# A change to a kernel

A Trainium2 kernel in Tile. Each change is traced through the code before it is run; then its result is given, and at the end why.

## The reference

~~~python
import jax, jax.numpy as jnp
from jax import lax
import numpy as np
D_MODEL = 1024
BATCH = 1
SEQ = 512
DEPTH = 1
D_MIX = D_MODEL
W_CONV = D_MIX // 2
W_LRU = D_MIX - W_CONV
N_CONV_GROUPS = 8
N_LRU_HEADS = 8
LRU_HEAD_DIM = W_LRU // N_LRU_HEADS
CONV_WIDTH = 31
LRU_CONV_WIDTH = 4
LRU_C = 8.0
D_FF = 2816
FFN_RES_SCALE = 0.5
RMS_EPS = 1e-6
LN_EPS = 1e-5
kernel_name = "macaron_conformer_conv_rglru_hybrid"
def rmsnorm(x, g):
    xf = x.astype(jnp.float32)
    y = xf * lax.rsqrt(jnp.mean(xf * xf, axis=-1, keepdims=True) + RMS_EPS)
    return (y * g.astype(jnp.float32)).astype(x.dtype)
def layernorm(x, g, b):
    xf = x.astype(jnp.float32)
    mu = jnp.mean(xf, axis=-1, keepdims=True)
    xc = xf - mu
    var = jnp.mean(xc * xc, axis=-1, keepdims=True)
    y = xc * lax.rsqrt(var + LN_EPS)
    return (y * g.astype(jnp.float32) + b.astype(jnp.float32)).astype(x.dtype)
def swiglu_ffn(x, w_gate, w_up, w_down):
    return (jax.nn.silu(x @ w_gate) * (x @ w_up)) @ w_down
def causal_depthwise_conv(x, w, b):
    k = w.shape[0]
    c = x.shape[-1]
    out = lax.conv_general_dilated(
        x, w[:, None, :].astype(x.dtype), window_strides=(1,), padding=[(k - 1, 0)],
        dimension_numbers=("NWC", "WIO", "NWC"), feature_group_count=c)
    return out + b.astype(x.dtype)
def block_diag_linear(x, w, b):
    bsz, s, _ = x.shape
    xh = x.reshape(bsz, s, N_LRU_HEADS, LRU_HEAD_DIM)
    y = jnp.einsum("bshi,hij->bshj", xh, w.astype(x.dtype))
    return y.reshape(bsz, s, W_LRU) + b.astype(x.dtype)
def rg_lru(x, w_a, b_a, w_x, b_x, lam):
    xf = x.astype(jnp.float32)
    r = jax.nn.sigmoid(block_diag_linear(x, w_a, b_a).astype(jnp.float32))
    i = jax.nn.sigmoid(block_diag_linear(x, w_x, b_x).astype(jnp.float32))
    log_a = -LRU_C * r * jax.nn.softplus(-lam.astype(jnp.float32))
    a = jnp.exp(log_a)
    mult = jnp.sqrt(-jnp.expm1(2.0 * log_a))
    bterm = mult * (i * xf)
    def combine(lhs, rhs):
        a1, b1 = lhs
        a2, b2 = rhs
        return a1 * a2, a2 * b1 + b2
    _, h = lax.associative_scan(combine, (a, bterm), axis=1)
    return h.astype(x.dtype)
def hybrid_mixer(h, w_in, conv_dw, conv_dw_bias, conv_ln_g, conv_ln_b,
                 lru_conv_w, lru_conv_b, lru_w_a, lru_b_a, lru_w_x, lru_b_x, lru_lambda, w_out):
    z = h @ w_in
    c_val, c_gate, r_x, r_gate = jnp.split(
        z, [W_CONV, 2 * W_CONV, 2 * W_CONV + W_LRU], axis=-1)
    u = c_val * jax.nn.sigmoid(c_gate)
    u = causal_depthwise_conv(u, conv_dw, conv_dw_bias)
    u = jax.nn.silu(layernorm(u, conv_ln_g, conv_ln_b))
    xr = causal_depthwise_conv(r_x, lru_conv_w, lru_conv_b)
    yr = rg_lru(xr, lru_w_a, lru_b_a, lru_w_x, lru_b_x, lru_lambda)
    yr = yr * jax.nn.gelu(r_gate, approximate=True)
    return jnp.concatenate([u, yr], axis=-1) @ w_out
def setup_inputs(seed: int = 0) -> dict:
    key = jax.random.key(seed)
    ks = jax.random.split(key, 32)
    f32 = jnp.float32
    nrm = lambda k, shape, scale: jax.random.normal(k, shape, f32) * scale
    gain = lambda k, n: 1.0 + 0.02 * jax.random.normal(k, (n,), f32)
    d_in = 2 * W_CONV + 2 * W_LRU
    u = jax.random.uniform(ks[20], (W_LRU,), f32, 0.9, 0.999)
    a0 = u ** (1.0 / LRU_C)
    lru_lambda = jnp.log(a0) - jnp.log1p(-a0)
    return {
        "x": jax.random.normal(ks[0], (BATCH, SEQ, D_MODEL), f32),
        "ffn1_norm": gain(ks[1], D_MODEL),
        "ffn1_w_gate": nrm(ks[2], (D_MODEL, D_FF), D_MODEL ** -0.5),
        "ffn1_w_up": nrm(ks[3], (D_MODEL, D_FF), D_MODEL ** -0.5),
        "ffn1_w_down": nrm(ks[4], (D_FF, D_MODEL), D_FF ** -0.5),
        "mix_norm": gain(ks[5], D_MODEL),
        "w_in": nrm(ks[6], (D_MODEL, d_in), D_MODEL ** -0.5),
        "conv_dw": nrm(ks[7], (CONV_WIDTH, W_CONV), CONV_WIDTH ** -0.5),
        "conv_dw_bias": nrm(ks[8], (W_CONV,), 0.02),
        "conv_ln_g": gain(ks[9], W_CONV),
        "conv_ln_b": nrm(ks[10], (W_CONV,), 0.02),
        "lru_conv_w": nrm(ks[11], (LRU_CONV_WIDTH, W_LRU), LRU_CONV_WIDTH ** -0.5),
        "lru_conv_b": nrm(ks[12], (W_LRU,), 0.02),
        "lru_w_a": nrm(ks[13], (N_LRU_HEADS, LRU_HEAD_DIM, LRU_HEAD_DIM), LRU_HEAD_DIM ** -0.5),
        "lru_b_a": nrm(ks[14], (W_LRU,), 0.02),
        "lru_w_x": nrm(ks[15], (N_LRU_HEADS, LRU_HEAD_DIM, LRU_HEAD_DIM), LRU_HEAD_DIM ** -0.5),
        "lru_b_x": nrm(ks[16], (W_LRU,), 0.02),
        "lru_lambda": lru_lambda,
        "w_out": nrm(ks[17], (D_MIX, D_MODEL), D_MIX ** -0.5),
        "ffn2_norm": gain(ks[18], D_MODEL),
        "ffn2_w_gate": nrm(ks[19], (D_MODEL, D_FF), D_MODEL ** -0.5),
        "ffn2_w_up": nrm(ks[21], (D_MODEL, D_FF), D_MODEL ** -0.5),
        "ffn2_w_down": nrm(ks[22], (D_FF, D_MODEL), D_FF ** -0.5),
        "final_norm": gain(ks[23], D_MODEL),
    }
def reference(x, ffn1_norm, ffn1_w_gate, ffn1_w_up, ffn1_w_down, mix_norm, w_in,
              conv_dw, conv_dw_bias, conv_ln_g, conv_ln_b, lru_conv_w, lru_conv_b,
              lru_w_a, lru_b_a, lru_w_x, lru_b_x, lru_lambda, w_out,
              ffn2_norm, ffn2_w_gate, ffn2_w_up, ffn2_w_down, final_norm):
    for _ in range(DEPTH):
        x = x + FFN_RES_SCALE * swiglu_ffn(rmsnorm(x, ffn1_norm), ffn1_w_gate, ffn1_w_up, ffn1_w_down)
        x = x + hybrid_mixer(rmsnorm(x, mix_norm), w_in, conv_dw, conv_dw_bias, conv_ln_g, conv_ln_b,
                             lru_conv_w, lru_conv_b, lru_w_a, lru_b_a, lru_w_x, lru_b_x,
                             lru_lambda, w_out)
        x = x + FFN_RES_SCALE * swiglu_ffn(rmsnorm(x, ffn2_norm), ffn2_w_gate, ffn2_w_up, ffn2_w_down)
    return rmsnorm(x, final_norm)
_drawn_inputs = setup_inputs
def setup_inputs(seed=0):
    import zlib
    import numpy as np
    out = dict(_drawn_inputs(seed))
    spreads = {}
    factors = {'ffn1_norm': 5.973,
     'mix_norm': 4.944,
     'conv_dw_bias': 30.064,
     'conv_ln_g': 50.944,
     'conv_ln_b': 56.488,
     'lru_b_a': 32.127,
     'lru_b_x': 23.253,
     'ffn2_norm': 8.0,
     'final_norm': 8.474,
     'lru_conv_b': 3.748}
    for name, (base, spread) in spreads.items():
        noise = np.random.default_rng([zlib.crc32(name.encode()), seed]).standard_normal(out[name].shape)
        drawn = base * np.exp(spread * noise) if base else spread * noise
        out[name] = __import__('jax').numpy.asarray(drawn.astype(out[name].dtype))
    for name, factor in factors.items():
        out[name] = (out[name] * factor).astype(out[name].dtype)
    return out
~~~

## The kernel

This version passes the check below. Parts that the changes do not touch are left out, as marked.

~~~python
from contextlib import ExitStack
import concourse.bass as bass
import concourse.tile as tile
from concourse import mybir
from concourse.masks import make_identity
from concourse._compat import with_exitstack
F32 = mybir.dt.float32
F32R = mybir.dt.float32r
AF = mybir.ActivationFunctionType
ALU = mybir.AluOpType
P = 128
D = 1024
KT = 8
# ... lines 14 to 26 stand in the diff
PR_LRU = 0
# ... lines 28 to 33 stand in the diff
A, B, ALL = (0, HT), (HT, HT), (0, T)
# ... lines 35 to 45 stand in the diff
    nc = tc.nc
    V, S, G, PE = nc.vector, nc.scalar, nc.gpsimd, nc.tensor
    cp = ctx.enter_context(tc.tile_pool(name="cp", bufs=1))
    wp = ctx.enter_context(tc.tile_pool(name="wp", bufs=4))
    sp = ctx.enter_context(tc.tile_pool(name="sp", bufs=2))
    pb = ctx.enter_context(tc.tile_pool(name="pb", bufs=8, space=bass.MemoryType.PSUM))
    dp = ctx.enter_context(tc.tile_pool(name="dp", bufs=1, space=bass.MemoryType.DRAM))
    uid = [0]
    def nm(s):
        uid[0] += 1
        return f"{s}_{uid[0]}"
    def const(shape, name, dt=F32):
        return cp.tile(shape, dt, name=name, tag=name)
    def bank(name):
        return pb.tile([P, T], F32, name=nm(name), tag="pb")
    def slot(shape, name, dt=F32):
        return sp.tile(shape, dt, name=nm(name), tag="act", bufs=ACT_BUFS)
    def two(name, dt=F32):
        return [slot([P, 2, T], name, dt) for _ in range(2)]
    xt = [const([P, D], f"xt{t}") for t in range(4)]
    neghalf = const([P, 1], "neghalf")
    lneps = const([P, 1], "lneps")
    nsp = const([P, 4], "nsp")
    h_hi = const([P, KT, T], "h_hi", F32R)
    h_lo = const([P, KT, T], "h_lo", F32R)
    ident = const([P, P], "ident")
    ones = const([P, P], "ones")
# ... lines 73 to 81 stand in the diff
    nc.sync.dma_start(xt[1], x[P:2 * P, :])
    def load_gain(i):
        g = sp.tile([P, D], F32, name=nm("gbc"), tag="gbc", bufs=1)
        nc.sync.dma_start(g, gains[i:i + 1, :].broadcast_to([P, D]))
        return g
    clock = {"pe": 0.0, "dve": 0.0, "pool": 0.0}
    chains, convs, pool_convs, sides, done = [], [], [], [], {}
    def dve(us):
        clock["dve"] = max(clock["dve"], clock["pe"] - 3.0) + us
    def step_chains():
        for c in list(chains):
            with tc.high_priority(offset=c[0]):
                if next(c[1], None) is None:
                    chains.remove(c)
    def step_convs():
        while convs and clock["dve"] < clock["pe"]:
            with tc.high_priority(offset=PR_CONV):
                us = next(convs[0], None)
# ... lines 100 to 103 left out
        while pool_convs and clock["pool"] < clock["pe"]:
            clock["pool"] = max(clock["pool"], clock["pe"] - 3.0)
            with tc.high_priority(offset=PR_CONV):
                us = next(pool_convs[0], None)
            if us is None:
                pool_convs.pop(0)
            else:
                clock["pool"] += us
    def step():
        step_chains()
        step_convs()
    def need(key):
        while key not in done:
            assert chains or convs or pool_convs, key
# ... lines 118 to 144 stand in the diff
            for s in u.slabs:
                if s not in first:
                    first[s] = i
                    order.append(s)
                last[s] = i
        put, live, used = [0, 0, 0], 0, 0
        for i, u in enumerate(units):
            while used < len(order) and first[order[used]] <= i:
                used += 1
            for stage in range(3):
                while put[stage] < min(used + AHEAD[stage], len(order)):
                    s = order[put[stage]]
# ... lines 157 to 166 stand in the diff
                        slab_lo(s)
                    put[stage] += 1
# ... lines 169 to 180 stand in the diff
                            sides.remove(g)
            if u.evac is not None:
                u.evac()
    def split_ahead(srcs, kept):
# ... lines 185 to 191 stand in the diff
            G.dma_start(dst[:, 1, :], lo.bitcast(F32))
            yield 1
    def mm_feat(ps, s, t0, n):
        hi = s.hi.rearrange("p (k f) -> p k f", k=KT)
        lo = s.lo.rearrange("p (k f) -> p k f", k=KT)
        for i, (w, h) in enumerate(((hi, h_hi), (hi, h_lo), (lo, h_hi))):
# ... lines 198 to 203 stand in the diff
        ss = sp.tile([P, 2], F32, name=nm("ss"), tag="ss", bufs=4)
        S.activation(xn, xt[t], AF.Square, scale=1.0 / 32.0, accum_out=ss[:, 0:1])
        ins = G.tensor_scalar_add(ss[:, 0:1], ss[:, 0:1], RMS_EPS)
        if not pinned[0]:
            tc.keep_in_program_order(ins)
        G.tensor_tensor(out=ss[:, 1:2], in0=ss[:, 0:1], in1=neghalf, op=ALU.pow)
        return xn, ss
    def norm_scale(t, xs, g):
        xn, ss = xs
        if not isinstance(g, list):
            V.scalar_tensor_tensor(out=xn, in0=xt[t], scalar=ss[:, 1:2], in1=g,
# ... lines 215 to 217 left out
        for oh in range(2):
            sl = slice(oh * 512, (oh + 1) * 512)
            V.scalar_tensor_tensor(out=xn[:, sl], in0=xt[t][:, sl], scalar=ss[:, 1:2],
                                   in1=g[oh], op0=ALU.mult, op1=ALU.mult)
    def transposed(t, xs):
        pts = []
        for hf in range(2):
            pt = bank("ptr").rearrange("p (a b) -> p a b", a=4)
            for k in range(4):
                ins = PE.transpose(pt[:, k, :], xs[0][:, (hf * 4 + k) * P:(hf * 4 + k + 1) * P],
                                   ident)
                if pinned[0]:
                    tc.keep_in_program_order(ins)
            dst = (slice(None), slice(hf * 4, hf * 4 + 4), slice(t * P, (t + 1) * P))
            S.copy(h_hi[dst], pt)
            pts.append((pt, dst))
        return pts
    def transposed_lo(pts):
# ... lines 236 to 242 stand in the diff
        yield 1
        for t, x_ in zip(ts, xs):
# ... lines 245 to 258 stand in the diff
            mm_feat(box[key][:, :n], s, t0, n)
        def gate_out(t0, n):
            box["s"] = sp.tile([P, T], F32, name=nm("sg"), tag="sg", bufs=2)
            S.activation(box["s"][:, :n], box["gate"][:, :n], AF.Silu)
        def up_out(t0, n):
            s, a = box["s"], acts[j]
            V.tensor_mul(s[:, :n], box["up"][:, :n], s[:, :n])
            S.copy(a[:, 0, t0:t0 + n], s[:, :n])
            V.tensor_sub(a[:, 1, t0:t0 + n], s[:, :n], a[:, 0, t0:t0 + n].bitcast(F32))
            dve(0.8 if n == 256 else 1.3)
        out_ = []
# ... lines 270 to 281 stand in the diff
        PE.matmul(ps, ahi, wlo, start=False, stop=False)
        PE.matmul(ps, alo, whi, start=False, stop=last)
    def add_res(t, oh, ps, scale):
        sl = xt[t][:, oh * 512:(oh + 1) * 512]
        V.scalar_tensor_tensor(out=sl, in0=ps, scalar=scale, in1=sl,
                               op0=ALU.mult, op1=ALU.add)
        dve(0.66)
    def cols(oh):
# ... lines 290 to 296 stand in the diff
                box["ps"] = [bank("pd") for _ in range(4)]
            for j in range(2):
# ... lines 299 to 314 stand in the diff
        def part(k, s, ts):
            if k == 0:
                for t in ts:
                    box[t] = [bank("pd") for _ in range(2)]
# ... lines 319 to 343 stand in the diff
            mm_feat(box[key][:, :n], s, t0, n)
        def gate_out(n):
# ... lines 346 to 352 stand in the diff
                    pool_convs.append(conv_pool(c))
                else:
                    convs.append(conv_dve(c))
        out_ = []
        for t0, n in parts:
            us = 5.44 * n / 512
            out_.append(Unit([sgt], us, lambda t0=t0, n=n: product("g", sgt, t0, n),
                             lambda n=n: gate_out(n)))
            out_.append(Unit([sv], us, lambda t0=t0, n=n: product("v", sv, t0, n),
                             lambda t0=t0, n=n: val_out(t0, n)))
        return out_
    cv, pm = {}, {}
    def conv_out(c):
        return cv.setdefault(c // 2, slot([P, 2, T], "cv"))[:, c % 2, :]
    def channel_sum(key, c, v):
        if key not in pm:
            pm[key] = [bank("pm"), 0]
        ps, n = pm[key]
        PE.matmul(ps, ones, v, start=n == 0, stop=n == 3)
        pm[key][1] += 1
    def conv_done(c):
        channel_sum("mean", c, conv_out(c))
        if pm["mean"][1] == 4:
            chains.append((PR_LN, layernorm()))
# ... lines 377 to 383 stand in the diff
            elif j == 1:
                V.tensor_scalar(out=to, in0=src, scalar1=par(c, P_DW + 1), scalar2=None,
                                op0=ALU.mult)
            else:
                V.scalar_tensor_tensor(out=o if j == TAPS - 2 else to, in0=src,
                                       scalar=par(c, P_DW + j), in1=to,
                                       op0=ALU.mult, op1=ALU.add)
            yield 0.66
        V.tensor_add(o, acc[0], o)
        yield 0.66
        conv_done(c)
    def conv_pool(c):
        acc, o = slot([P, 2, T], "ca"), conv_out(c)
        for j in range(0, TAPS, 2):
# ... lines 398 to 404 stand in the diff
                else:
                    S.activation(to[:, i, :], src, AF.Copy, scale=par(c, P_DW + j + i))
            if j:
                G.tensor_add(acc[:, :n, :], acc[:, :n, :], to[:, :n, :])
                yield 1.25 * n
        G.tensor_add(o, acc[:, 0, :], acc[:, 1, :])
        yield 1.25
        conv_done(c)
    def layernorm():
        mu = pm["mean"][0]
        sq = {}
        yield 1
# ... lines 417 to 430 left out
        hi, lo = two("uhi", F32R), two("ulo", F32R)
        half = [slice(0, HT), slice(HT, T)]
        for i, sl in enumerate(half):
# ... lines 434 to 441 left out
        for i, sl in enumerate(half):
            for c in range(4):
                v, o = conv_out(c)[:, sl], hi[c // 2][:, c % 2, sl]
                V.tensor_sub(lo[c // 2][:, c % 2, sl], v, o.bitcast(F32))
            dve(1.6)
        done["u"] = (hi, lo)
    lr = {}
    def rx_units():
        def product(c, s):
            if c == 0:
                lr["xr"] = two("xr")
            lr[c] = bank("pz")
            mm_feat(lr[c], s, 0, T)
# ... lines 455 to 464 stand in the diff
                chains.append((PR_LRU, lru()))
        out_ = []
        for c in range(4):
            s = Slab(split=ws_in[8 + c])
            out_.append(Unit([s], 5.44, lambda c=c, s=s: product(c, s), lambda c=c: evac(c)))
        return out_
    def rg_units():
        def product(c, s):
            if c == 0:
                lr["gl"] = two("gl")
            lr["g", c] = bank("pz")
            mm_feat(lr["g", c], s, 0, T)
        def evac(c):
            need("roots")
            tc.keep_in_program_order(
                S.activation(lr["gl"][c // 2][:, c % 2, :], lr["g", c], AF.Gelu_apprx_tanh))
            if c == 3:
                done["gl"] = True
        out_ = []
# ... lines 484 to 487 left out
    def lru():
        xr, r, i_, th = lr["xr"], two("r"), two("i"), two("th")
        for c in range(4):
            at = (slice(None), c % 2, slice(None))
# ... lines 492 to 501 left out
        for c in range(4):
            at = (slice(None), c % 2, slice(None))
            S.activation(th[c // 2][at], r[c // 2][at], AF.Tanh, scale=psp[:, c:c + 1])
        for c in range(4):
            at = (slice(None), c % 2, slice(None))
# ... lines 507 to 519 left out
        for _ in range(SCAN_LATER):
            yield 1
        for c in range(4):
            at = (slice(None), c % 2, slice(None))
            pin(V.tensor_tensor_scan(th[c // 2][at], r[c // 2][at], xr[c // 2][at],
                                     0.0, ALU.mult, ALU.add))
            dve(1.2)
        while "gl" not in done or convs:
            yield 1
        hi, lo = two("yhi", F32R), two("ylo", F32R)
        for q in range(2):
            pin(V.tensor_mul(th[q], th[q], lr["gl"][q]))
            S.copy(hi[q], th[q])
            V.tensor_sub(lo[q], th[q], hi[q].bitcast(F32))
            dve(2.4)
# ... lines 535 to 541 stand in the diff
            for t in ts if first else ():
                box[t] = [bank("po") for _ in range(2)]
            for t in ts:
                for oh in halves:
                    for c in cs:
                        at = (slice(None), c % 2, toks(t))
                        mm_tok(box[t][oh], hi[c // 2][at], lo[c // 2][at],
                               slabs[c].hi[:, cols(oh)], slabs[c].lo[:, cols(oh)],
                               first and c == 0, not first and c == 3)
        def fin(t, oh):
            add_res(t, oh, box[t][oh], 1.0)
            if oh:
                after(t)
# ... lines 555 to 558 left out
        out_ = [Unit(sy, 5.44, lambda t=t: part((t,), sy, "y", True)) for t in range(3)]
# ... lines 560 to 566 left out
    def softplus_consts():
        lam = ch[:, :, P_LAM]
        tt = sp.tile([P, 5, 4], F32, name="sc", tag="sc", bufs=1)
# ... lines 570 to 572 left out
        S.activation(e, e, AF.Exp, scale=-1.0)
# ... lines 574 to 581 left out
        V.scalar_tensor_tensor(out=q, in0=q, scalar=1.0, in1=s, op0=ALU.add, op1=ALU.mult)
        V.tensor_scalar_max(na, na, 0.0)
        V.scalar_tensor_tensor(out=q, in0=q, scalar=2.0, in1=na, op0=ALU.mult, op1=ALU.add)
        V.tensor_scalar_mul(psp, q, 8.0)
        V.tensor_scalar_mul(nsp, q, -8.0)
    row1 = sp.tile([1, P], F32, name="row1", tag="sg", bufs=2)
    V.memset(row1, 1.0)
    g1ps = [bank("g1") for _ in range(2)]
    for oh in range(2):
        PE.matmul(g1ps[oh], row1, grow[:, cols(oh)], start=True, stop=True)
    gains_of = {}
    G.memset(neghalf, -0.5)
    make_identity(nc, ident)
# ... lines 595 to 602 stand in the diff
            wv = w.rearrange("(c e) i j -> e i c j", e=2)
            nc.sync.dma_start(bd[0:64, i, :, 0:64], wv[0])
            nc.sync.dma_start(bd[64:128, i, :, 64:128], wv[1])
        softplus_consts()
        gains_of[2] = load_gain(1)
    def gain3():
        gains_of[3] = load_gain(2)
    def then(n):
        return lambda ts: chains.append(
            (PR_NORM, norm_chain(ts, gains_of[n], f"h{n}{ts[0] // 2}")))
    def do(fn):
        return [Unit([], 0.0, fn)]
    def wait(key):
        return do(lambda: need(key))
# ... lines 617 to 666 stand in the diff
    def final_norm(t):
        xn = slot([P, D], "xo")
        ss = sp.tile([P, 4], F32, name=nm("sf"), tag="ss", bufs=4)
        for oh in range(2):
            sl = cols(oh)
            add_res(t, oh, last["ps"][t][oh], 0.5)
            sq = sp.tile([P, 512], F32, name=nm("sqo"), tag="sg", bufs=2)
            S.activation(sq, xt[t][:, sl], AF.Square, scale=1.0 / 32.0,
                         accum_out=ss[:, oh:oh + 1])
            V.tensor_mul(xn[:, sl], xt[t][:, sl], last["g"][:, sl])
        G.tensor_scalar(out=ss[:, 2:3], in0=ss[:, 0:1], scalar1=ss[:, 1:2], scalar2=RMS_EPS,
                        op0=ALU.add, op1=ALU.add)
        G.tensor_tensor(out=ss[:, 3:4], in0=ss[:, 2:3], in1=neghalf, op=ALU.pow)
        for oh in range(2):
            sl = cols(oh)
            if oh == 0:
                V.tensor_scalar_mul(xn[:, sl], xn[:, sl], ss[:, 3:4])
                nc.sync.dma_start(out[t * P:(t + 1) * P, sl], xn[:, sl])
            else:
                S.mul(xn[:, sl], xn[:, sl], ss[:, 3:4])
# ... lines 687 to 697 stand in the diff
def kernel(**inputs):
    import numpy as np
    import concourse.bacc as bacc
    from concourse.bass_utils import run_bass_kernel_spmd
    f = {k: np.asarray(v) for k, v in inputs.items()}
    def feat_slabs(w):
# ... lines 704 to 713 stand in the diff
    chan = np.concatenate(rows, axis=0).reshape(P_N, 4, P).transpose(2, 1, 0)
    arrays = {
        "x": f["x"].reshape(T, D),
        "gains": np.stack([f["ffn1_norm"], f["mix_norm"], f["ffn2_norm"], f["final_norm"]]),
        "w_g1": feat_slabs(f["ffn1_w_gate"]),
        "w_u1": feat_slabs(f["ffn1_w_up"]),
        "w_d1a": down_a(f["ffn1_w_down"]),
        "w_d1b": down_b(f["ffn1_w_down"]),
        "w_in": feat_slabs(f["w_in"]),
        "chan": chan,
        "w_a": f["lru_w_a"],
        "w_x": f["lru_w_x"],
        "w_out": f["w_out"].reshape(8, P, D),
        "w_g2": feat_slabs(f["ffn2_w_gate"]),
        "w_u2": feat_slabs(f["ffn2_w_up"]),
        "w_d2a": down_a(f["ffn2_w_down"]),
# ... lines 730 to 736 stand in the diff
    with tile.TileContext(nc) as tc:
        layer_kernel(tc, *args)
    r = run_bass_kernel_spmd(nc, [arrays], core_ids=[0])
    return r.results[0]["out_0"].reshape(1, T, D)
~~~

## The check

Each version is built for the chip and then run in the instruction-level simulator with its race detector on. The run must end, and the outputs must be finite and agree with the reference within bounds. A version can fail by a data race, a semaphore race, a deadlock, NaN or inf, wrong values, a read of memory that it has not written, or a refusal by the build. The simulator fills memory that was never written with NaN and refuses most reads of bytes that still belong to an earlier tile. Tile gives a tile its slot at its first write; tiles of one tag take their slots in the order in which the code first writes them, while other ready work may be reordered; a deadlock over slots is found when the kernel is built.

## Change 1, to the kernel above

~~~diff
--- before.py
+++ after.py
@@ -14,13 +14,16 @@
 FF = 2816
 FT = 22
 T = 512
-NA = 10
-NB = FT - NA
+HALF = D // 2
+GROUPS = (8, 8, 6)
+NL = GROUPS[2]
 HT = 256
-RAW_BUFS = 3
+RAW_BUFS = 4
 HL_BUFS = 5
-ACT_BUFS = 19
-AHEAD = (5, 3, 2)
+ACT_BUFS = 13
+AHEAD = (8, 4, 3)
+PLAIN = (0, 1, 2, 12, 21)
+ASIDE = 16
 TAPS = 31
 PR_NORM = 800
 PR_CONV = -50
@@ -28,6 +31,8 @@
 PR_LN = 200
 PR_FIRST = 50
 PR_SIDE = -400
+PR_OUT = 300
+PR_COMB = 0
 SCAN_LATER = 5
 RMS_EPS = 1e-6
 LN_EPS = 1e-5
@@ -35,11 +40,15 @@
 (P_DW, P_DWB, P_LNG, P_LNB, P_LW, P_LCB, P_BA, P_BX, P_LAM, P_N) = (
     0, 31, 32, 33, 34, 38, 39, 40, 41, 42)
 class Slab:
-    def __init__(self, src=None, split=None, in_act=False):
-        self.src, self.split, self.in_act = src, split, in_act
+    def __init__(self, src=None, split=None, home=None, off=0):
+        self.src, self.split, self.home, self.off = src, split, home, off
+class Block:
+    home, split = None, None
+    def __init__(self, pair, kind):
+        self.pair, self.kind = pair, kind
 class Unit:
-    def __init__(self, slabs, us, mm, evac=None):
-        self.slabs, self.us, self.mm, self.evac = slabs, us, mm, evac
+    def __init__(self, slabs, us, mm, evac=None, aside=False):
+        self.slabs, self.us, self.mm, self.evac, self.aside = slabs, us, mm, evac, aside
 @with_exitstack
 def layer_kernel(ctx: ExitStack, tc, x, gains, w_g1, w_u1, w_d1a, w_d1b, w_in,
                  chan, w_a, w_x, w_out, w_g2, w_u2, w_d2a, w_d2b, out):
@@ -73,9 +82,9 @@
     ch = const([P, 4, P_N], "ch")
     bd = const([P, 2, 4, P], "bd")
     psp = const([P, 4], "psp")
-    ub = const([P, 4, 30 + T], "ub")
-    rxb = const([P, 4, 3 + T], "rxb")
-    const([P, 8], "even")
+    def shared(i, dt=F32R):
+        n = 34 * 64 if i < 2 else 32 * 64
+        return sp.tile([P, n], dt, name=nm(f"sx{i}"), tag=f"sx{i}", bufs=1)
     nc.sync.dma_start(xt[0], x[0:P, :])
     grow = sp.tile([1, D], F32, name="grow", tag="gbc", bufs=1)
     nc.sync.dma_start(grow, gains[0:1, :])
@@ -118,27 +127,63 @@
             clock["pe"] += 2.0
             step()
         return done[key]
+    def load(src):
+        raw = wp.tile([P, D], F32, name=nm("raw"), tag="raw", bufs=RAW_BUFS)
+        nc.sync.dma_start(raw, src)
+        return raw
+    def hl_tile(off):
+        hl = wp.tile([P, 2 * D + 64], F32R, name=nm("hl"), tag="hl", bufs=HL_BUFS)
+        return hl[:, off:off + 2 * D]
     def slab_load(s):
-        if s.split is None:
-            s.raw = wp.tile([P, D], F32, name=nm("raw"), tag="raw", bufs=RAW_BUFS)
-            nc.sync.dma_start(s.raw, s.src)
+        if isinstance(s, Block):
+            if s.kind == "g":
+                s.pair["g"] = load(s.pair["gate"])
+            elif s.kind == "t12":
+                s.pair["u"] = load(s.pair["up"])
+        elif s.split is None:
+            s.raw = load(s.src)
     def slab_hi(s):
-        if s.in_act:
-            s.hi, s.lo = slot([P, D], "whi", F32R), slot([P, D], "wlo", F32R)
+        if isinstance(s, Block):
+            block_hi(s)
+            return
+        if s.home is not None:
+            s.hi, s.lo = s.home()
         else:
-            hl = wp.tile([P, 2, D], F32R, name=nm("hl"), tag="hl", bufs=HL_BUFS)
-            s.hi, s.lo = hl[:, 0, :], hl[:, 1, :]
+            hl = hl_tile(s.off)
+            s.hi, s.lo = hl[:, 0:D], hl[:, D:2 * D]
         if s.split is None:
             S.copy(s.hi, s.raw)
-        elif s.in_act:
+        elif s.home is not None:
             nc.sync.dma_start(s.hi.bitcast(F32), s.split[:, 0, :])
             nc.sync.dma_start(s.lo.bitcast(F32), s.split[:, 1, :])
         else:
-            nc.sync.dma_start(hl.bitcast(F32), s.split)
+            nc.sync.dma_start(hl.bitcast(F32).rearrange("p (s d) -> p s d", s=2), s.split)
     def slab_lo(s):
         if s.split is None:
             V.tensor_sub(s.lo, s.raw, s.hi.bitcast(F32))
             dve(1.15)
+    def block_hi(s):
+        p = s.pair
+        b11, b21 = p["g"][:, 0:HALF], p["g"][:, HALF:D]
+        b12, b22 = p["u"][:, 0:HALF], p["u"][:, HALF:D]
+        if s.kind in ("t12", "t34"):
+            t = wp.tile([P, D], F32, name=nm("tt"), tag="tt", bufs=2)
+            a, b = t[:, 0:HALF], t[:, HALF:D]
+            if s.kind == "t12":
+                p["t2"] = b
+                V.tensor_sub(a, b12, b11)
+                V.tensor_sub(b, b22, a)
+            else:
+                V.tensor_sub(a, b22, b12)
+                V.tensor_sub(b, b21, p["t2"])
+            dve(1.37)
+            s.raw = t
+        else:
+            s.raw = p["g"] if s.kind == "g" else b22
+        n = HALF if s.kind == "b22" else D
+        hl = hl_tile(ASIDE)
+        s.hi, s.lo = hl[:, 0:n], hl[:, D:D + n]
+        S.copy(s.hi, s.raw)
     def run(units):
         order, last, first = [], {}, {}
         for i, u in enumerate(units):
@@ -157,10 +202,10 @@
                     if stage == 0:
                         slab_load(s)
                     elif stage == 1:
-                        if live >= HL_BUFS and put[1] >= used and not s.in_act:
+                        if live >= HL_BUFS and put[1] >= used and s.home is None:
                             break
                         slab_hi(s)
-                        live += not s.in_act
+                        live += s.home is None
                     else:
                         if put[2] >= put[1]:
                             break
@@ -169,12 +214,12 @@
             u.mm()
             for s in u.slabs:
                 if last[s] == i:
-                    live -= not s.in_act
+                    live -= s.home is None
             n = round(u.us / 2.72)
             for _ in range(n):
                 clock["pe"] += u.us / n
                 step()
-            if n:
+            if u.aside:
                 for g in sides[:1]:
                     with tc.high_priority(offset=PR_SIDE):
                         if next(g, None) is None:
@@ -185,7 +230,6 @@
         for src, dst in zip(srcs, kept):
             raw, hi, lo = slot([P, D], "sraw"), slot([P, D], "shi", F32R), slot([P, D], "slo", F32R)
             nc.sync.dma_start(raw, src)
-            yield 1
             S.copy(hi, raw)
             V.tensor_sub(lo, raw, hi.bitcast(F32))
             G.dma_start(dst[:, 0, :], hi.bitcast(F32))
@@ -198,6 +242,13 @@
             for k in range(KT):
                 PE.matmul(ps, w[:, k, :], h[:, k, t0:t0 + n],
                           start=(i == 0 and k == 0), stop=(i == 2 and k == KT - 1))
+    def mm_block(ps, b, a, first):
+        (whi, wlo), (hhi, hlo) = b, a
+        for i, (w, h) in enumerate(((whi, hhi), (whi, hlo), (wlo, hhi))):
+            for k in range(4):
+                PE.matmul(ps[:, 0:HT], w[:, k * P:(k + 1) * P], h[:, k, :],
+                          start=(first and i == 0 and k == 0), stop=(i == 2 and k == 3),
+                          skip_group_check=not first)
     pinned = [False]
     def norm_stats(t):
         xn = slot([P, D], "xn")
@@ -236,7 +287,40 @@
         for pt, dst in pts:
             V.tensor_sub(h_lo[dst], pt, h_hi[dst].bitcast(F32))
             dve(0.66)
-    def norm_chain(ts, g, key=None):
+    def quarters(t, pts, q):
+        (p0, _), (p1, _) = pts
+        at = (slice(None), slice(None), toks(t % 2))
+        for key in ("a11", "a12") if t == 0 else ("s1", "s3") if t == 2 else ():
+            q[key] = slot([P, 4, HT], key)
+        if t < 2:
+            S.copy(q["a11"][at], p0)
+            S.copy(q["a12"][at], p1)
+        else:
+            S.copy(q["s1"][at], p1)
+            V.tensor_add(q["s1"][at], p0, q["s1"][at])
+            V.tensor_sub(q["s3"][at], q["a11"][at], p0)
+            dve(1.4)
+        if t == 3:
+            chains.append((PR_COMB, sums(q)))
+    def sums(q):
+        yield 1
+        V.tensor_sub(q["a11"], q["s1"], q["a11"])
+        V.tensor_sub(q["a12"], q["a12"], q["a11"])
+        dve(2.4)
+        yield 1
+        for i, key in enumerate(("s1", "a11", "s3", "a12")):
+            to = shared(i)[:, 0:2 * D].rearrange("p (s k t) -> p s k t", s=2, k=4)
+            S.copy(to[:, 0], q[key])
+            V.tensor_sub(to[:, 1], q[key], to[:, 0].bitcast(F32))
+            dve(1.2)
+            q[f"S{i + 1}"] = (to[:, 0], to[:, 1])
+            if i % 2:
+                yield 1
+        for key, ks, ts in (("A11", 0, A), ("A12", 4, A), ("A22", 4, B)):
+            at = (slice(None), slice(ks, ks + 4), slice(ts[0], ts[0] + ts[1]))
+            q[key] = (h_hi[at], h_lo[at])
+        done[q["name"]] = True
+    def norm_chain(ts, g, key=None, q=None):
         xs = [norm_stats(t) for t in ts]
         for t, x_ in zip(ts, xs):
             norm_scale(t, x_, g)
@@ -245,14 +329,17 @@
             p = transposed(t, x_)
             yield 1
             transposed_lo(p)
+            if q is not None:
+                quarters(t, p, q)
         if key is not None:
             done[key] = True
     class Acts(dict):
         def __missing__(self, j):
             self[j] = slot([P, 2, T], "act", F32R)
             return self[j]
-    def ffn_units(acts, j, wg, wu, parts):
-        sg_, su_ = Slab(wg[j]), Slab(wu[j])
+    def ffn_units(acts, j, g, u_, parts):
+        off = ASIDE if len(parts) == 2 else 0
+        sg_, su_ = Slab(g, off=off), Slab(u_, off=off)
         box = {}
         def product(key, s, t0, n):
             box[key] = bank("p" + key)
@@ -270,12 +357,62 @@
         for t0, n in parts:
             us = 5.44 * n / 512
             out_.append(Unit([sg_], us, lambda t0=t0, n=n: product("gate", sg_, t0, n),
-                             lambda t0=t0, n=n: gate_out(t0, n)))
+                             lambda t0=t0, n=n: gate_out(t0, n), n == T))
             out_.append(Unit([su_], us, lambda t0=t0, n=n: product("up", su_, t0, n),
-                             lambda t0=t0, n=n: up_out(t0, n)))
+                             lambda t0=t0, n=n: up_out(t0, n), n == T))
         return out_
+    def seven_units(acts, j, g, u_, q):
+        pair = {"gate": g, "up": u_}
+        bg, bt, b2, bt2 = (Block(pair, k) for k in ("g", "t12", "b22", "t34"))
+        right = {"B11": (bg, 0), "B21": (bg, 1), "T1": (bt, 0), "T2": (bt, 1), "B22": (b2, 0),
+                 "T3": (bt2, 0), "T4": (bt2, 1)}
+        box = {}
+        h0, h1 = slice(0, HT), slice(HT, T)
+        def product(to, b, a, first):
+            if first:
+                box[to] = bank("p" + to)
+            blk, i = right[b]
+            sl = slice(i * HALF, (i + 1) * HALF)
+            mm_block(box[to], (blk.hi[:, sl], blk.lo[:, sl]), q[a], first)
+        def evac(to, fn):
+            with tc.high_priority(offset=PR_OUT):
+                fn(box[to][:, 0:HT])
+        def m1(ps):
+            box["s"] = sp.tile([P, T], F32, name=nm("sg"), tag="sg", bufs=2)
+            S.copy(box["s"][:, h0], ps)
+        def m5(ps):
+            box["m"] = sp.tile([P, T], F32, name=nm("um"), tag="um", bufs=2)
+            S.copy(box["m"][:, h1], ps)
+        def u2(ps):
+            S.copy(box["m"][:, h0], ps)
+        def c11(ps):
+            V.tensor_add(box["s"][:, h0], ps, box["s"][:, h0])
+            S.activation(box["s"][:, h0], box["s"][:, h0], AF.Silu)
+            dve(0.42)
+        def c12(ps):
+            V.tensor_add(box["m"][:, h0], ps, box["m"][:, h0])
+            dve(0.42)
+        def c22(ps):
+            V.tensor_add(box["m"][:, h1], ps, box["m"][:, h1])
+            dve(0.42)
+        def c21(ps):
+            s, a = box["s"], acts[j]
+            S.activation(s[:, h1], ps, AF.Silu)
+            V.tensor_mul(s, s, box["m"])
+            S.copy(a[:, 0, :], s)
+            V.tensor_sub(a[:, 1, :], s, a[:, 0, :].bitcast(F32))
+            dve(1.4)
+        units = []
+        for to, b, a, first, fn in (("x", "B11", "A11", True, m1), ("z", "T1", "S1", True, m5),
+                                    ("x", "T2", "S2", False, u2), ("w", "B21", "A12", True, c11),
+                                    ("z", "B22", "S4", False, c12), ("x", "T3", "S3", False, c22),
+                                    ("x", "T4", "A22", False, c21)):
+            units.append(Unit([right[b][0]], 1.41,
+                              lambda to=to, b=b, a=a, first=first: product(to, b, a, first),
+                              lambda to=to, fn=fn: evac(to, fn)))
+        return units
     def early_units(acts, wg, wu, between):
-        e = [ffn_units(acts, j, wg, wu, [A, B]) for j in range(2)]
+        e = [ffn_units(acts, j, wg[j], wu[j], [A, B]) for j in range(2)]
         return e[0][:2] + e[1][:2] + between + e[0][2:] + e[1][2:]
     def mm_tok(ps, ahi, alo, whi, wlo, first, last):
         PE.matmul(ps, ahi, whi, start=first, stop=False)
@@ -290,7 +427,7 @@
         return slice(oh * 512, (oh + 1) * 512)
     def toks(t):
         return slice(t * P, (t + 1) * P)
-    def down_a_units(wd, acts):
+    def down_a_units(wd, acts, n):
         box = {}
         def unit(oh, kp, s):
             if kp == 0:
@@ -299,16 +436,16 @@
                 k = 2 * kp + j
                 for t in range(4):
                     mm_tok(box["ps"][t], acts[k][:, 0, toks(t)], acts[k][:, 1, toks(t)],
-                           s.hi[:, cols(j)], s.lo[:, cols(j)], k == 0, k == NA - 1)
+                           s.hi[:, cols(j)], s.lo[:, cols(j)], k == 0, k == n - 1)
         def fin(oh):
             for t in range(4):
                 add_res(t, oh, box["ps"][t], 0.5)
         out_ = []
         for oh in range(2):
-            for kp in range(NA // 2):
+            for kp in range(n // 2):
                 s = Slab(wd[oh, kp])
                 out_.append(Unit([s], 5.44, lambda oh=oh, kp=kp, s=s: unit(oh, kp, s),
-                                 (lambda oh=oh: fin(oh)) if kp == NA // 2 - 1 else None))
+                                 (lambda oh=oh: fin(oh)) if kp == n // 2 - 1 else None, True))
         return out_
     def down_b_units(wd, acts, after):
         box = {}
@@ -319,25 +456,27 @@
             for t in ts:
                 for oh in range(2):
                     mm_tok(box[t][oh], acts[k][:, 0, toks(t)], acts[k][:, 1, toks(t)],
-                           s.hi[:, cols(oh)], s.lo[:, cols(oh)], k == 0, k == NB - 1)
+                           s.hi[:, cols(oh)], s.lo[:, cols(oh)], k == 0, k == NL - 1)
         def fin(ts):
             for t in ts:
                 for oh in range(2):
                     add_res(t, oh, box[t][oh], 0.5)
             after(ts)
-        slabs = [Slab(wd[k]) for k in range(NB)]
-        out_ = [Unit([s], 5.44, lambda k=k, s=s: part(k, s, (0, 1, 2, 3)))
-                for k, s in enumerate(slabs[:NB - 4])]
+        slabs = [Slab(wd[k]) for k in range(NL)]
+        out_ = [Unit([s], 5.44, lambda k=k, s=s: part(k, s, (0, 1, 2, 3)), None, True)
+                for k, s in enumerate(slabs[:NL - 4])]
         for ts in ((0, 1), (2, 3)):
-            for k in range(NB - 4, NB):
+            for k in range(NL - 4, NL):
                 out_.append(Unit([slabs[k]], 2.72,
                                  lambda k=k, ts=ts: part(k, slabs[k], ts),
-                                 (lambda ts=ts: fin(ts)) if k == NB - 1 else None))
+                                 (lambda ts=ts: fin(ts)) if k == NL - 1 else None, ts[0] == 0))
         return out_
+    mx = {}
     def par(c, i):
         return ch[:, c, i:i + 1]
     def zc_units(c, parts):
-        sgt, sv = Slab(split=ws_in[4 + c]), Slab(split=ws_in[c])
+        off = ASIDE if len(parts) == 2 else 0
+        sgt, sv = Slab(split=ws_in[4 + c], off=off), Slab(split=ws_in[c], off=off)
         box = {}
         def product(key, s, t0, n):
             box[key] = bank("pz")
@@ -346,7 +485,7 @@
             box["s"] = sp.tile([P, T], F32, name=nm("sgc"), tag="sg", bufs=2)
             S.activation(box["s"][:, :n], box["g"][:, :n], AF.Sigmoid)
         def val_out(t0, n):
-            V.tensor_mul(ub[:, c, 30 + t0:30 + t0 + n], box["v"][:, :n], box["s"][:, :n])
+            V.tensor_mul(mx["ub"][:, c, 30 + t0:30 + t0 + n], box["v"][:, :n], box["s"][:, :n])
             dve(0.7)
             if t0 + n == T:
                 if c == 1:
@@ -377,7 +516,7 @@
     def conv_dve(c):
         acc, o = [bank("pc"), bank("pc")], conv_out(c)
         for j in range(TAPS):
-            src, to = ub[:, c, j:j + T], acc[j % 2]
+            src, to = mx["ub"][:, c, j:j + T], acc[j % 2]
             if j == 0:
                 V.tensor_scalar(out=to, in0=src, scalar1=par(c, P_DW),
                                 scalar2=par(c, P_DWB), op0=ALU.mult, op1=ALU.add)
@@ -398,7 +537,7 @@
             n = min(2, TAPS - j)
             to = acc if j == 0 else slot([P, 2, T], "cm")
             for i in range(n):
-                src = ub[:, c, j + i:j + i + T]
+                src = mx["ub"][:, c, j + i:j + i + T]
                 if j + i == 0:
                     S.activation(to[:, i, :], src, AF.Identity, scale=par(c, P_DW),
                                  bias=par(c, P_DWB))
@@ -455,10 +594,10 @@
         def evac(c):
             pz, acc = lr[c], bank("px")
             S.activation(acc, pz, AF.Identity, scale=par(c, P_LW + 3), bias=par(c, P_LCB))
-            S.copy(rxb[:, c, 3:3 + T], pz)
+            S.copy(mx["rxb"][:, c, 3:3 + T], pz)
             for k in range(3):
                 V.scalar_tensor_tensor(out=lr["xr"][c // 2][:, c % 2, :] if k == 2 else acc,
-                                       in0=rxb[:, c, k:k + T], scalar=par(c, P_LW + k),
+                                       in0=mx["rxb"][:, c, k:k + T], scalar=par(c, P_LW + k),
                                        in1=acc, op0=ALU.mult, op1=ALU.add)
                 dve(0.69)
             if c == 3:
@@ -535,7 +674,14 @@
         done["y"] = (hi, lo)
     def out_units(after):
         sy = [Slab(split=ws_out[4 + c]) for c in range(4)]
-        su = [Slab(split=ws_out[c], in_act=c > 0) for c in range(4)]
+        def two_parts(make):
+            t = make()
+            return t[:, 0:D], t[:, D:2 * D]
+        def tt():
+            return wp.tile([P, D], F32, name=nm("tt"), tag="tt", bufs=2).bitcast(F32R)
+        homes = [None, lambda: two_parts(lambda: shared(2)), lambda: two_parts(lambda: shared(3)),
+                 lambda: (tt(), tt())]
+        su = [Slab(split=ws_out[c], home=homes[c]) for c in range(4)]
         box = {}
         def part(ts, slabs, key, first, cs=range(4), halves=(0, 1)):
             hi, lo = need(key)
@@ -595,8 +741,10 @@
     G.memset(ones, 1.0 / 512.0)
     G.memset(lneps, LN_EPS)
     G.memset(bd, 0.0)
-    G.memset(ub[:, :, 0:30], 0.0)
-    G.memset(rxb[:, :, 0:3], 0.0)
+    def mixer_inputs():
+        for i, (key, n) in enumerate((("ub", 30), ("rxb", 3))):
+            mx[key] = shared(i, F32)[:, 0:4 * (n + T)].rearrange("p (c t) -> p c t", c=4)
+            G.memset(mx[key][:, :, 0:n], 0.0)
     def mixer_params():
         nc.sync.dma_start(ch, chan)
         for i, w in enumerate((w_a, w_x)):
@@ -617,50 +765,71 @@
     def rest_of_x():
         for t in (2, 3):
             nc.sync.dma_start(xt[t], x[t * P:(t + 1) * P, :])
-        chains.append((PR_FIRST, norm_chain((2, 3), g1ps, "h11")))
+        chains.append((PR_FIRST, norm_chain((2, 3), g1ps, "h11", q1)))
     def drams(name, n):
         return [dp.tile([P, 2, D], F32, name=f"{name}{i}", tag=f"{name}{i}") for i in range(n)]
     ws_in, ws_out = drams("wsi", 16), drams("wso", 8)
-    u = []
-    a1, b1, a2, b2 = Acts(), Acts(), Acts(), Acts()
+    q1, q2 = {"name": "q1"}, {"name": "q2"}
+    def ffn(a0, wg, wu, wd, q, between=()):
+        us, late, acts = [], [], [a0] + [Acts() for _ in GROUPS[1:]]
+        js = iter(range(FT))
+        def put(more, n):
+            us.extend(more[:n] + late + more[n:])
+            late.clear()
+        ready = False
+        for gi, n in enumerate(GROUPS):
+            for i in range(n):
+                j = next(js)
+                if j < 2:
+                    continue
+                if j in PLAIN:
+                    put(ffn_units(acts[gi], i, wg[j], wu[j], [ALL]), 1)
+                    continue
+                if not ready:
+                    us.extend(wait(q["name"]))
+                    ready = True
+                m = seven_units(acts[gi], i, wg[j], wu[j], q)
+                put(m[:6], 2)
+                late.append(m[6])
+            if gi < 2:
+                put(down_a_units(wd[gi], acts[gi], n), 1)
+            if gi == 0:
+                us.extend(between)
+        assert not late
+        return us, acts[2]
+    for_later = [w_in[i] for i in range(16)] + [w_out[i] for i in range(8)]
+    a1, a2 = Acts(), Acts()
     e = early_units(a1, w_g1, w_u1, wait("h11"))
-    u += e[:1] + do(rest_of_x) + e[1:]
-    u += do(lambda: sides.append(split_ahead(
-        [w_in[i] for i in range(16)] + [w_out[i] for i in range(8)], ws_in + ws_out)))
-    for j in range(2, NA):
-        u += ffn_units(a1, j, w_g1, w_u1, [ALL])
-    u += down_a_units(w_d1a, a1)
-    u += do(mixer_params)
-    for j in range(NB):
-        u += ffn_units(b1, j, w_g1[NA:], w_u1[NA:], [ALL])
+    u = e[:1] + do(rest_of_x) + e[1:]
+    u += do(lambda: sides.append(split_ahead(for_later, ws_in + ws_out)))
+    f1, b1 = ffn(a1, w_g1, w_u1, w_d1a, q1, do(mixer_params))
+    u += f1
     u += down_b_units(w_d1b, b1, then(2))
+    u += do(mixer_inputs)
     z0, z1 = zc_units(0, [A, B]), zc_units(1, [A, B])
     u += wait("h20") + z0[:2] + z1[:2] + wait("h21") + z0[2:] + z1[2:] + do(gain3)
     u += zc_units(2, [ALL])
     u += rx_units() + zc_units(3, [ALL]) + rg_units()
     u += out_units(lambda t: chains.append(
-        (PR_NORM, norm_chain((t,), gains_of[3], f"h3{t // 2}" if t % 2 else None))))
+        (PR_NORM, norm_chain((t,), gains_of[3], f"h3{t // 2}" if t % 2 else None, q2))))
     u += wait("h30")
     u += early_units(a2, w_g2, w_u2, wait("h31"))
-    for j in range(2, NA):
-        u += ffn_units(a2, j, w_g2, w_u2, [ALL])
-    u += down_a_units(w_d2a, a2)
-    for j in range(NB):
-        u += ffn_units(b2, j, w_g2[NA:], w_u2[NA:], [ALL])
+    f2, b2 = ffn(a2, w_g2, w_u2, w_d2a, q2)
+    u += f2
     last = {}
     def final(k, s):
         if k == 0:
             last["ps"] = [[bank("pdl"), bank("pdl")] for _ in range(4)]
             last["g"] = load_gain(3)
         last[k] = s
-        if k < NB - 4:
+        if k < NL - 4:
             for t in range(4):
                 for oh in range(2):
                     final_mm(t, oh, k)
-        elif k == NB - 1:
+        elif k == NL - 1:
             for t in range(4):
                 for oh in range(2):
-                    for kk in range(NB - 4, NB):
+                    for kk in range(NL - 4, NL):
                         final_mm(t, oh, kk)
             for t in range(4):
                 final_norm(t)
@@ -687,11 +856,11 @@
                 nc.scalar.dma_start(out[t * P:(t + 1) * P, sl], xn[:, sl])
     def final_mm(t, oh, k):
         mm_tok(last["ps"][t][oh], b2[k][:, 0, toks(t)], b2[k][:, 1, toks(t)],
-               last[k].hi[:, cols(oh)], last[k].lo[:, cols(oh)], k == 0, k == NB - 1)
-    slabs = [Slab(w_d2b[k]) for k in range(NB)]
+               last[k].hi[:, cols(oh)], last[k].lo[:, cols(oh)], k == 0, k == NL - 1)
+    slabs = [Slab(w_d2b[k]) for k in range(NL)]
     for k, s in enumerate(slabs):
-        u.append(Unit([s] if k < NB - 1 else slabs[NB - 4:], 5.44, lambda k=k, s=s: final(k, s)))
-    for _ in norm_chain((0, 1), g1ps):
+        u.append(Unit([s] if k < NL - 1 else slabs[NL - 4:], 5.44, lambda k=k, s=s: final(k, s)))
+    for _ in norm_chain((0, 1), g1ps, None, q1):
         pass
     pinned[0] = True
     run(u)
@@ -704,10 +873,11 @@
         n = w.shape[1] // P
         return w.reshape(KT, P, n, P).transpose(2, 1, 0, 3).reshape(n, P, KT * P)
     def down_a(w):
-        w = w[:NA * P].reshape(NA // 2, 2, P, 2, 512)
-        return w.transpose(3, 0, 2, 1, 4).reshape(2, NA // 2, P, D)
+        n = GROUPS[0]
+        w = w[:2 * n * P].reshape(2, n // 2, 2, P, 2, 512)
+        return w.transpose(0, 4, 1, 3, 2, 5).reshape(2, 2, n // 2, P, D)
     def down_b(w):
-        return w[NA * P:].reshape(NB, P, D)
+        return w[-NL * P:].reshape(NL, P, D)
     rows = [f["conv_dw"]] + [f[k][None] for k in ("conv_dw_bias", "conv_ln_g", "conv_ln_b")]
     rows += [f["lru_conv_w"]]
     rows += [f[k][None] for k in ("lru_conv_b", "lru_b_a", "lru_b_x", "lru_lambda")]
@@ -730,7 +900,8 @@
         "w_d2b": down_b(f["ffn2_w_down"]),
     }
     arrays = {"in_" + k: np.ascontiguousarray(v) for k, v in arrays.items()}
-    nc = bacc.Bacc("TRN2", target_bir_lowering=False, num_devices=1)
+    nc = bacc.Bacc("TRN2", target_bir_lowering=False, num_devices=1,
+                   dynamic_dma_scratch_size=4096)
     args = [nc.dram_tensor(k, a.shape, mybir.dt.from_np(a.dtype), kind="ExternalInput").ap()
             for k, a in arrays.items()]
     args.append(nc.dram_tensor("out_0", (T, D), F32, kind="ExternalOutput").ap())
~~~

### Trace

1. The hunks in order:
   - Constants: `GROUPS = (8, 8, 6)`, `RAW_BUFS` 3 to 4, `ACT_BUFS` 19 to 13, `AHEAD` to (8, 4, 3).
   - `Slab` gets `home` and `off`; `Block` is new; `Unit` gets `aside`.
   - `ub`, `rxb` and `even` go; tags `sx0`..`sx3` (one slot each) come.
   - `hl` grows to 2112 columns; tag `tt` (two slots) comes; `block_hi` forms weight differences.
   - `split_ahead` loses a yield.
   - `mm_block`, `quarters`, `sums` and `seven_units` are new, with tag `um`.
   - The down products are regrouped, the mixer reads `mx`, the output weights get homes, and the host layout of `down_a`/`down_b` changes.
   - The DMA scratch is set to 4096.

2. Algebra of the seven products. With tokens halved (A) and K halved, `quarters` gives s1 = A21+A22 and s3 = A11-A21. `sums` then makes a11 = S1-A11 = S2 and a12 = A12-S2 = S4. Weights: T1 = B12-B11, T2 = B22-T1, T3 = B22-B12. "V.tensor_sub(b, b21, p["t2"])" gives B21-T2, the negative of the usual T4.
   - Bank x holds M1, then M1+M6, then +M7, then +A22·(B21-T2), which is C21.
   - Bank w plus the saved M1 is C11.
   - Bank z holds M5, then M5+M3; added to the saved M1+M6 it is C12.
   - Saved M5 plus x after M7 is C22.
   
   Gate is s (h0 = C11, h1 = C21) and up is m (h0 = C12, h1 = C22). All four are right.

3. Is a11 overwritten before s3 reads it? s3 is formed in `quarters` for t = 2 and 3, and `sums` is appended only "if t == 3", so the read precedes the overwrite. Reference tiles t = 0 and 1 write both halves of a11 and a12 through `toks(t % 2)`; t = 2 and 3 write both halves of s1 and s3. All 256 columns are written.

4. Accumulation after a read. M1 starts bank x with `start=True`; the later products use `start=False`. The Trainium skill's PSUM page says bits stay set until a matmul with `first_mm` clears that bank and quadrant, and permits a synchronised read in mid accumulation. x, z and w are separate tiles with a bank each, so no other start clears x. Tile orders the evacuating read against the next matmul. This closes.

5. Bank and buffer lifetimes with the delayed seventh unit. "put(m[:6], 2)" yields x', z', then the old seventh unit. Live banks are then x, x', z', soon w': four of eight. Tag `sg`: s of block j and s of j+1 make two; s of j+2 follows `c21` of j. Tag `um`: the same count, two. A PLAIN unit's gate takes the second `sg` slot before the late unit. Flush: j = 7 and 15 are flushed by `down_a` after its kp = 0 unit, which reads acts 0 and 1 only; act 7 is read at kp = 3. j = 20 is flushed inside plain j = 21, so `assert not late` holds.

6. Weight blocks. Slab order is g, t12, b22, t34. `g` and `up` are loaded at stage 0 of g and t12; b22 and t34 read the same raws. Four raw slots hold two pairs. A load issued eight ahead may wait for the t34 differences of an earlier pair, which need only loads issued before it. In tag `tt`, t34 takes the second slot while reading T2 in the first; the next t12 reuses the first afterwards. b22 uses n = 512: hi and lo are both 512 wide and `right` indexes only half 0. The hl offset 16 + 2048 = 2064 fits in 2112.

7. Can the deeper prefetch lock the SP queue at the mixer boundary? At the first output unit the four `sy` slabs are used, so eight ahead reaches four `su` and the first four raws of FFN2, which need no release. The fifth raw comes when `su` slabs are in use. Stage 1 reaches four ahead, and the `su` slabs with homes are exempt from the `live` break while su[0] is the fifth hl. Their DMAs are coded before that fifth raw.

8. Shared tags. sx0: S1 of FFN1, then `ub`, then S1 of FFN2. `mixer_inputs` is coded after the down units, hence after every seven-product read. `ub` needs 4·542 = 2168 of 2176 columns; `rxb` needs 2060. The pads are memset and the rest is written by `val_out` and `evac` before the convolutions read. sx2, sx3 and both `tt` tiles serve output weights after FFN1, and are rewritten only after the output matmuls.

9. Does `split_ahead` finish before its DRAM tiles are read? It needs 24 steps. Units with `aside`: 2 (j = 2) + 8 + 2 (j = 12) + 8 + 2 (j = 21) + 6 in down_b = 28. The first mixer slab is fetched during down_b and wants ws_in[4], written at the fifth step. Every tile is written first.

10. Act slots. FFN1 group 0: eight acts plus three split tiles is 11. At the start: a11, a12, two xn, acts 0 and 1, s1, s3 make eight. Mixer: cv 2, ca, cm, xr 2, r 2, i 2, th 2 make 12; gl comes after `need("roots")`, and whether i is released by then lies in left-out lines. Six slots fewer equals the three hi/lo pairs that moved from `act` to homes. Output phase: u and y 8, xn, a11, a12, next xn is 12 or 13; those xn are released by transposes needing no further act slot. This is the least settled count.

11. SBUF in bytes. Constants about 55072; sx 33792; raw 16384, hl 42240, tt 8192; act 53248; gbc 4096; ss 128; sg 4096; um 4096; sc 96. Sum 221440. The Trainium skill's SBUF page gives 224 KiB less scratch; with 4 KiB scratch that is 225280. The old printed sum was about 211,500 of about 212,800, so unseen tiles hold at most about 1,300. It fits. Whether a 4 KiB scratch affects GpSimd DMAs is not stated; they are 128 rows of 4 KiB.

12. Operands. Every DVE add or subtract in `quarters` and the evacuations has one PSUM input; GpSimd touches SBUF only. mm_block operands are float32r, written by copies or subtractions with that dtype. The `tt` home is a float32 tile bitcast, filled by DMA like the existing `hi.bitcast(F32)` path.

13. Host layout. 2048 rows reshape to (2, 4, 2, 128, 2, 512), transposed to group, oh, kp, row, j, column; `wd[gi]` then `wd[oh, kp]` matches `cols(j)`. The last six row tiles go to `down_b`, used with NL = 6; `final` handles k = 0, 1 early and 2..5 at the end.

14. Weighing: no certain fault appears. The riskiest new access is the resumed accumulation in bank x, closed by the retained written bits and separate tiles. The remaining doubt is a slot deadlock in the mixer with 13 act slots. The forecast is a pass.

Verdict before the run: it passes the check (chance of passing: 77 in 100).

### Result

The version passed the check.

## Why change 1 passed

A near version produced NaN or inf:

~~~text
NonfiniteError: wso5_122 has 262144 nan elements, 100%
~~~

From that version to this one:

~~~diff
--- before.py
+++ after.py
@@ -358,5 +358,5 @@
             us = 5.44 * n / 512
             out_.append(Unit([sg_], us, lambda t0=t0, n=n: product("gate", sg_, t0, n),
-                             lambda t0=t0, n=n: gate_out(t0, n)))
+                             lambda t0=t0, n=n: gate_out(t0, n), n == T))
             out_.append(Unit([su_], us, lambda t0=t0, n=n: product("up", su_, t0, n),
                              lambda t0=t0, n=n: up_out(t0, n), n == T))
@@ -470,5 +470,5 @@
                 out_.append(Unit([slabs[k]], 2.72,
                                  lambda k=k, ts=ts: part(k, slabs[k], ts),
-                                 (lambda ts=ts: fin(ts)) if k == NL - 1 else None))
+                                 (lambda ts=ts: fin(ts)) if k == NL - 1 else None, ts[0] == 0))
         return out_
     mx = {}
~~~

The change could most easily break in `split_ahead`. Its generator writes one DRAM tile per resumption, so 24 are needed: `ws_in` 16, `ws_out` 8. The kernel before the change resumed it after every unit with `if n:`; now only `if u.aside:` does.

Before the mixer the passing version has 28 such units: 6 from plain blocks 2, 12 and 21, 16 from `down_a_units`, 6 from `down_b_units`. Mixer units set no `aside`, and those of FFN2 come after the output units.

In the near version the plain gate units and the four `ts == (0, 1)` units lack the flag: 3 + 16 + 2 = 21. That writes `wsi0` to `wsi15` and `wso0` to `wso4`. `sy` takes `ws_out[4 + c]` first, so `wso4` is good and `wso5` is the first unwritten tile read. The message names exactly that tile, and 262144 is 128 · 2 · 1024, the whole of it.

Tile can order a read only after writes that the code issues before it; here the write came later in the code, so no dependency could supply it. The rule follows from the code and the message. By count, `n == T` alone gives 24 and `ts[0] == 0` alone gives 25; neither was run.

On a chip. No chip run of this version is shown, and a pass in the simulator leaves that open.

The trace in hindsight. Step 9 decided it: it counted 24 steps needed and "2 (j = 2) + 8 + 2 (j = 12) + 8 + 2 (j = 21) + 6 in down_b = 28", which recounts correctly, a margin of four. The "one PSUM input" of step 12 should read at most one, since the `V.tensor_sub` in `c21` reads SBUF alone. Step 14 ranked the resumed accumulation in bank x as riskiest, while the near version broke at the place step 9 closed. The act-slot count in step 10 rested partly on left-out lines, and the space sum in step 11 on unseen tiles; the pass settles for the build that 13 slots do not deadlock and that the tiles fit.

To carry over. When a background generator that fills tiles is moved from every unit to flagged units, count for each tile the flagged units coded before its first read and compare with the number of tiles written up to and including it, remembering that flagged units after that read do not help that tile.
